# A change to a kernel

A Trainium2 kernel in Tile for eight cores. Each change is traced through the code before it is run; then its result is given, and at the end why.

## The inputs

From the reference program:

~~~python
D_MODEL = 1024
BATCH = 1
SEQ = 512
DEPTH = 2
GRID_W = 64
CTX_LEN = 256
EPS = 1e-6
RNN_WIDTH = D_MODEL
RNN_BLOCKS = 16
RNN_BLOCK = RNN_WIDTH // RNN_BLOCKS
CONV_W = 4
CONV_PAD_L = 2
LRU_C = 8.0
SGU_WIDTH = D_MODEL
SGU_CHUNK = 128
SGU_GROUPS = 8
SGU_GROUP_CH = SGU_WIDTH // SGU_GROUPS
N_HEADS = 16
N_KV_HEADS = 4
Q_PER_KV = N_HEADS // N_KV_HEADS
HEAD_DIM = 64
D_ATTN = N_HEADS * HEAD_DIM
WINDOW = 128
ATT_BLOCK = 128
BAND = ATT_BLOCK + 2 * WINDOW
ATT_SCALE = HEAD_DIM ** -0.5
ROPE_BASE = 10000.0
ROPE_FREQS = HEAD_DIM // 4
N_BRANCH = 3
D_FF = 4 * D_MODEL
OFF_A = 0
OFF_B = OFF_A + RNN_WIDTH
OFF_Q = OFF_B + 2 * SGU_WIDTH
OFF_K = OFF_Q + D_ATTN
OFF_V = OFF_K + N_KV_HEADS * HEAD_DIM
OFF_G = OFF_V + N_KV_HEADS * HEAD_DIM
IN_WIDTH = OFF_G + N_BRANCH * D_MODEL
kernel_name = 'hybrid_prefix_diffusion_block'
_first_inputs = setup_float32
_narrow_inputs = setup_float32
~~~

The reference program's inputs, by name, type and shape, before any split over the cores:

~~~text
x: bfloat16 [1, 512, 1024]
c: bfloat16 [1, 1024]
ctx: bfloat16 [1, 256, 1024]
c_ctx: bfloat16 [1024]
w_mod: bfloat16 [2, 1024, 6144]
b_mod: bfloat16 [2, 6144]
g_norm1: bfloat16 [2, 1024]
w_in: bfloat16 [2, 1024, 7680]
conv_w: bfloat16 [2, 4, 1024]
conv_b: bfloat16 [2, 1024]
lru_wa: bfloat16 [2, 2, 16, 64, 64]
lru_ba: bfloat16 [2, 2, 1024]
lru_wx: bfloat16 [2, 2, 16, 64, 64]
lru_bx: bfloat16 [2, 2, 1024]
lru_lambda: bfloat16 [2, 2, 1024]
sgu_ln_g: bfloat16 [2, 1024]
sgu_ln_b: bfloat16 [2, 1024]
sgu_w: bfloat16 [2, 8, 128, 128]
sgu_b: bfloat16 [2, 8, 128]
q_norm_g: bfloat16 [2, 64]
k_norm_g: bfloat16 [2, 64]
sink: bfloat16 [2, 16]
w_branch: bfloat16 [2, 3, 1024, 1024]
w_out: bfloat16 [2, 1024, 1024]
g_norm2: bfloat16 [2, 1024]
w_ff1: bfloat16 [2, 1024, 4096]
w_ff2: bfloat16 [2, 4096, 1024]
~~~

## The kernel

This version passes the check below. Parts that the changes do not touch are left out, as marked.

~~~python
import math
import numpy as np
import ml_dtypes
import concourse.bass as bass
import concourse.tile as tile
from concourse import mybir
BF = mybir.dt.bfloat16
F32 = mybir.dt.float32
I32 = mybir.dt.int32
ACT = mybir.ActivationFunctionType
ALU = mybir.AluOpType
AX = mybir.AxisListType
CORES = ("core_a", "core_b", "hbm")
GROUPS = [list(range(8))]
D = 1024
EPS = 1e-6
# ... lines 17 to 42 left out
def _rope_tables():
    rows = 8
# ... lines 45 to 54 left out
def _consts():
    ident = np.eye(128, dtype=np.float32)
# ... lines 57 to 68 left out
def _sel16():
    k, ii = np.arange(16) // 2, np.arange(16) % 2
# ... lines 71 to 74 left out
class Seq:
    def __init__(self, name, n):
        self.name, self.n, self.nt = name, n, n // 128
class Tok:
    def __init__(self, name, seq, off, xi):
        self.name, self.seq, self.off, self.xi = name, seq, off, xi
        self.sl = slice(off, off + 256)
def kernel(tc, ins, outs):
    nc = tc.nc
    out = outs[0]
    V, S, P, T = nc.vector, nc.scalar, nc.gpsimd, nc.tensor
    SY = nc.sync
    X = Seq("x", 512)
    C = Seq("c", 256)
    X0, X1, TC = Tok("x0", X, 0, 0), Tok("x1", X, 256, 0), Tok("c", C, 0, 1)
# ... lines 90 to 95 left out
    def phase(name):
        p = S.preload_act_table_set(name)
        for i in ph["ins"] + ([ph["pre"]] if ph["pre"] is not None else []):
            tc.add_manual_dep(p.ins, i.name, order_only, reason="act table")
        ph["pre"], ph["ins"] = p.ins, []
    def actf(o, i, f, **k):
        r = S.activation(o, i, f, **k)
        if f in TABLED:
            tc.add_manual_dep(r.ins, ph["pre"].name, order_only, reason="act table")
            ph["ins"].append(r.ins)
        return r
    def bcast(o, i, sname, **k):
        with tc.collective(replica_groups=GROUPS, shared_outs=[o], sems=1, stream=sname) as cc:
            (r,) = cc.sems
            inc = cc.remote_dma_broadcast_einops(o, i, remote_sem=r, **k)
            cc.wait_inc(r, inc, acquire=[o])
    def rscatter(o, i, sname, pat):
        with tc.collective(replica_groups=GROUPS, shared_outs=[o], shared_ins=[i], sems=1, stream=sname) as cc:
            (r,) = cc.sems
            inc = cc.remote_dma_broadcast_einops(o, i, remote_sem=r, reduce=pat, op=ALU.add)
            cc.wait_inc(r, inc, acquire=[o], acquire_for_writing=[i])
    with (
# ... lines 118 to 122 left out
        tc.psum_pool(name="mmp", bufs=4) as mmp,
        tc.psum_pool(name="lgp", bufs=2) as lgp,
    ):
        def mmt():
            return mmp.tile([128, 512], F32, name="mm")
        def trt():
            return mmt()[:].bitcast(BF)
        cc2 = cst.tile([128, 2], BF, name="cc2")
        SY.dma_start(out=cc2[:, 0:1], in_=ins["c"][0].rearrange("(p o) -> p o", o=1))
        SY.dma_start(out=cc2[:, 1:2], in_=ins["c_ctx"][:].rearrange("(p o) -> p o", o=1))
        sync_dep = mybir.DependencyInfo(mybir.DependencyClass.Sync, mybir.DependencyReason.DATA)
        paced = []
        def bulk(dst, src, after=None):
            d = SY.dma_start(out=dst, in_=src)
            if len(paced) > 2:
                tc.add_manual_dep(d.ins, paced[-3].name, sync_dep, reason="pace")
            if after is not None:
                tc.add_manual_dep(d.ins, after.name, sync_dep, reason="pace")
            paced.append(d.ins)
            return d
        wmA = act.tile([128, 2 * D], BF, name="P4", bufs=3)
        bulk(wmA[:], ins["w_mod"][0, :, 0:2 * D])
        xin = {}
        for tk in (TC, X0, X1):
            t = act.tile([128, 256], BF, name=f"dl{tk.name}")
            src = ins["ctx"][0, :, :] if tk is TC else ins["x"][0, bass.ds(pid * 32 + tk.off, 32), :]
            SY.dma_start(out=t[:], in_=src.rearrange("p (q n) -> (p q) n", q=4))
            xin[tk] = t
        ctab = cst.tile([128, 1024], BF, name="ctab")
        SY.dma_start(out=ctab[:], in_=nc.inline_tensor(_consts(), name="ctabd")[:])
# ... lines 153 to 162 stand in the diff
        sel16 = cst.tile([16, 512], BF, name="sel16")
        bd = cst.tile([128, 8, 128], BF, name="bd")
# ... lines 165 to 177 stand in the diff
                    for l in range(2):
                        SY.dma_start(out=bdv[h * 64:h * 64 + 64, l, :, w, h * 64:h * 64 + 64],
                                     in_=ins[nm][l, :, h].rearrange("d i j -> i d j"))
        def load_consts3():
            SY.dma_start(out=brow[:, 0:128], in_=ins["q_norm_g"][:].rearrange("(o l) c -> o (l c)", o=1))
            SY.dma_start(out=brow[:, 128:256], in_=ins["k_norm_g"][:].rearrange("(o l) c -> o (l c)", o=1))
            SY.dma_start(out=brow[:, 256:512], in_=ins["sgu_ln_b"][:].rearrange("(o l) c -> o (l c)", o=1))
            SY.dma_start(out=brow[:, 512:516], in_=ins["sink"][:].rearrange("(o l) c -> o (l c)", o=1))
            SY.dma_start(out=brow[:, 516:772], in_=ins["sgu_b"][:].rearrange("l o c -> o (l c)"))
            SY.dma_start(out=swr[:], in_=ins["sgu_w"][:, 0].rearrange("l p q -> p l q"))
            SY.dma_start(out=sel16[:], in_=nc.inline_tensor(_sel16(), name="sel16d")[:])
        def load_win(l):
            w = ins["w_in"]
            wtok = wts.tile([128, 8, 384], BF, name="wtok")
            wch = wts.tile([128, 5, 8, 128], BF, name="wch")
# ... lines 193 to 200 stand in the diff
                load_consts2()
            ld(wtok[:, :, 0:128], pid * 128 + 3072, 128)
            ld(wtok[:, :, 256:384], pid * 128 + 2048, 128)
            if l == 0:
                load_consts3()
            ld(wch[:, 1], pid * 128 + 1024, 128)
            for b in range(3):
                ld(wch[:, 2 + b], pid * 128 + 4608 + 1024 * b, 128)
            return wtok, wch
        def load_rest(l):
            wb = wts.tile([128, 3, 8, 128], BF, name="wb")
            for b in range(3):
                bulk(wb[:, b], ins["w_branch"][l, b].rearrange("(k p) c -> p k c", p=128))
            wo = wts.tile([128, D], BF, name="wo")
            bulk(wo[:], ins["w_out"][l])
            f1 = wts.tile([128, 8, 512], BF, name="f1")
            bulk(f1[:], ins["w_ff1"][l].rearrange("(k p) c -> p k c", p=128))
            f2 = wts.tile([128, 4, D], BF, name="f2")
            bulk(f2[:], ins["w_ff2"][l].rearrange("(k p) c -> p k c", p=128))
# ... lines 220 to 222 left out
        epst = cst.tile([128, 1], F32, name="epst")
        V.memset(epst[:], EPS)
        tiny = cst.tile([128, 1], F32, name="tiny")
        V.memset(tiny[:], 1e-18)
        lnh = cst.tile([128, 1], F32, name="lnh")
        V.memset(lnh[:], math.log(0.5))
        mods = [{}, {}]
        colt = cst.tile([128, 128], F32, name="colt")
        bcol, gcol = colt[:, 0:96], colt[:, 96:128]
        def mod_part(l, w0, nw, wsrc):
# ... lines 233 to 241 left out
            def finish():
# ... lines 243 to 246 left out
                for i in range(nw):
# ... lines 248 to 252 left out
                    if w in (2, 5):
                        mb = modp.tile([128, 16], BF, name="mb", bufs=2)
                        V.tensor_copy(mb[:], mv.rearrange("p k i -> p (k i)"))
                        pt = trt()
# ... lines 257 to 268 left out
        def sumsq(tk, src):
            jk = wk.tile([128, 256], F32, name="jk")
            ss = wk.tile([128, 1], F32, name="ss", bufs=3)
# ... lines 272 to 286 left out
        def norm_ag(tk, A, B, dgr=None):
            if dgr is None:
                dgr = rstd_of(tk)
            pt = mmt()
            for hf in range(2):
                T.matmul(pt[:, hf * 128:(hf + 1) * 128], xr[tk][:, hf * 128:(hf + 1) * 128], dgr[:], start=True, stop=True)
            pv = pt[:, 0:256].rearrange("p (h q t) -> p q h t", h=2, q=4)
            tm = wk.tile([128, 8, 32], F32, name="tm")
            hs = act.tile([128, 8, 32], BF, name=f"hs{tk.name}")
            bc = lambda a: a[:, :, tk.xi:tk.xi + 1].to_broadcast([128, 8, 32])
            V.tensor_tensor(tm[:].rearrange("p (q h) t -> p q h t", h=2), pv, bc(A).rearrange("p (q h) t -> p q h t", h=2), ALU.mult)
            V.tensor_tensor(hs[:], tm[:], bc(B), ALU.add)
            sq = tk.seq
            if tk.off == 0:
                hTs[sq] = act.tile([128, 8, sq.n], BF, name=f"hT{sq.name}")
            hT = hTs[sq]
            bcast(hT[:, :, tk.sl].rearrange("p k (r t) -> p k r t", r=8), hs[:], tk.name, repeat="R p k t -> S p k R t")
        phase(GSET)
        cf = cst.tile([128, 2], F32, name="cf")
        ct = cst.tile([128, 2], F32, name="ct")
        c4 = cst.tile([128, 4], BF, name="c4")
        with tc.manual_schedule(engines=MAN):
            actf(ct[:], cc2[:], ACT.Tanh, scale=0.5)
            V.tensor_scalar(ct[:], ct[:], 0.5, 0.5, ALU.mult, ALU.add)
            V.tensor_tensor(cf[:], ct[:], cc2[:], ALU.mult)
            V.tensor_copy(c4[:, 0:2], cf[:])
            V.tensor_tensor(c4[:, 2:4], cf[:], c4[:, 0:2], ALU.subtract)
            phase(NSET)
            fin0 = mod_part(0, 0, 2, lambda w: (wmA, w))
            dgrs = {}
            sss = {}
            for tk in (TC, X0, X1):
                sss[tk] = sumsq(tk, xin[tk])
                xr[tk] = act.tile([128, 256], F32, name=f"xr{tk.name}")
                V.tensor_copy(xr[tk][:], xin[tk][:])
# ... lines 322 to 341 stand in the diff
            t1 = cst.tile([128, 4], F32, name="t1")
# ... lines 343 to 362 stand in the diff
        lnb = cst.tile([128, 2, 128], BF, name="lnb")
        def consts_late():
            ps = mmt()
            T.matmul(ps[:], ones[0:1, :], brow[:, 0:512], start=True, stop=True)
            for l in range(2):
                for i in range(2):
                    V.tensor_scalar(qkgf[:, l, i], ps[:, l * 64:l * 64 + 64], 0.125, None, ALU.mult)
                V.tensor_copy(qkgf[:, l, 2], ps[:, 128 + l * 64:192 + l * 64])
            V.tensor_copy(lnb[:].rearrange("p l c -> p (l c)"), ps[:, 256:512])
            pt = trt()
            for l in range(2):
                T.transpose(pt[:, l * 128:(l + 1) * 128], swr[:, l, :], ident)
            V.tensor_copy(swt[:].rearrange("p l c -> p (l c)"), pt[:, 0:256])
            ps = mmt()
            for l in range(2):
                T.matmul(ps[:, l * 128:(l + 1) * 128], lnb[:, l, :], swt[:, l, :], start=True, stop=False)
                T.matmul(ps[:, l * 128:(l + 1) * 128], ones[0:1, :], brow[:, 516 + l * 128:644 + l * 128], start=False, stop=True)
            V.tensor_copy(sgc[:].rearrange("p l c -> p (l c)"), ps[:, 0:256])
        rc = [None, None]
        rs = [None, None]
        def rope_tab(l, E):
            rcl = cst.tile([128, 4, 3, 64], F32, name="rcl")
            rt = wk.tile([128, 2, 4, 64], F32, name="rt", bufs=1)
            SY.dma_start(out=rt[:].rearrange("p a t d -> p (a t d)"), in_=rtd[:])
            rsl = cst.tile([128, 4, 3, 64], F32, name="rsl")
            gs = cst.tile([128, 3, 64], F32, name="gs")
            fv = lambda a: a.rearrange("p i (a h f) -> p (i a) h f", a=2, h=2)
            E.tensor_copy(fv(gs[:]), fv(qkgf[:, l])[:, :, ::-1, :])
            bt = lambda i: rt[:, i].unsqueeze(2).to_broadcast([128, 4, 3, 64])
            bg = lambda a: a.unsqueeze(1).to_broadcast([128, 4, 3, 64])
            E.tensor_tensor(rcl[:], bt(0), bg(qkgf[:, l]), ALU.mult)
            E.tensor_tensor(rsl[:], bt(1), bg(gs[:]), ALU.mult)
            rc[l], rs[l] = rcl, rsl
# ... lines 396 to 400 left out
        def new_r(s, full):
            r = {"full": full}
            r["qk"] = act.tile([128, s.nt, 3, 64], F32, name=f"qk{s.name}")
            r["v"] = act.tile([128, s.nt, 64], BF, name=f"v{s.name}")
            if full:
# ... lines 406 to 408 left out
                r["ug"] = act.tile([128, s.n], BF, name=f"ug{s.name}")
            return r
        def sect(s, i):
            ps = mmt()
            hT = hTs[s]
            for h in range(s.n // 256):
                for k in range(8):
                    T.matmul(ps[:, h * 256:(h + 1) * 256], W["wch"][:, i, k, :], hT[:, k, h * 256:(h + 1) * 256], start=k == 0, stop=k == 7)
            return ps[:, 0:s.n]
        def tok(s, r, t):
            ps = mmt()
            lo, hi = (0, 384) if r["full"] else (128, 256)
# ... lines 421 to 430 left out
        def rnn_a(s):
            ps = sect(s, 0)
            V.tensor_copy(xap[s][:, 2:2 + s.n], ps)
        def rnn_conv(l, s, r):
            n = s.n
            ps = mmt()
            for k in range(4):
                T.matmul(ps[:, 0:n], dg[:, l * 4 + k, :], xap[s][:, k:k + n], start=k == 0, stop=k == 3)
            r["xc"] = act.tile([128, n], BF, name=f"xc{s.name}")
            V.tensor_scalar(r["xc"][:], ps[:, 0:n], prm[:, 8 + l:9 + l], None, ALU.add)
            r["Ta"] = act.tile([128, 2, n], F32, name=f"Ta{s.name}")
            rt4 = act.tile([128, 4, 2, n], BF, name=f"Bc{s.name}")
            for i, x in enumerate(("th", "Tx", "a2", "h")):
                r[x] = rt4[:, i]
# ... lines 445 to 453 left out
        def rnn_p(s, r):
            for d in range(2):
                V.scalar_tensor_tensor(r["Tx"][:, d], r["Tx"][:, d], 1.0, r["xc"][:], ALU.add, ALU.mult)
        def rnn_exp(l, s, r):
            for d in range(2):
                i = l * 2 + d
                actf(r["Ta"][:, d], r["Ta"][:, d], ACT.Exp, bias=c1[:, i:i + 1], scale=c1[:, i:i + 1])
                P.tensor_tensor(r["a2"][:, d], r["Ta"][:, d], r["Ta"][:, d], ALU.mult)
        def rnn_mid(l, s, r):
            th = r["th"]
            for d in range(2):
                V.scalar_tensor_tensor(th[:, d], r["a2"][:, d], 1.0, th[:, d], ALU.add, ALU.mult)
                actf(th[:, d], th[:, d], ACT.Ln, bias=tiny[:])
                actf(th[:, d], th[:, d], ACT.Exp, bias=lnh[:], scale=0.5)
        def rnn_scan(l, s, r, h0, need_y=True):
# ... lines 469 to 476 left out
            if need_y:
                r["ya"] = act.tile([128, n], BF, name=f"ya{s.name}")
                V.tensor_tensor(r["ya"][:], r["h"][:, 0], r["h"][:, 1], ALU.add)
# ... lines 480 to 488 left out
        def sgu_rstd(s, r):
            nt = s.nt
            ma = r["ma"]
            sm = wk.tile([128, nt, 2], F32, name=f"sm{s.name}")
            V.tensor_reduce(sm[:], ma[:].rearrange("p r (t c) -> p t c r", c=2), AX.X, ALU.add)
            mq = wk.tile([128, nt, 8], F32, name=f"mq{s.name}")
            mvw = ma[:].rearrange("p r (t c) -> p t c r", c=2)[:, :, 0, :]
            V.tensor_tensor(mq[:], mvw, mvw, ALU.mult)
            s2 = wk.tile([128, nt], F32, name=f"s2{s.name}")
            V.tensor_reduce(s2[:], mq[:], AX.X, ALU.add)
            mu = wk.tile([128, nt], F32, name=f"mu{s.name}")
            V.tensor_scalar(mu[:], sm[:, :, 0], 0.125, None, ALU.mult)
            V.tensor_tensor(s2[:], s2[:], sm[:, :, 1], ALU.add)
            m2 = wk.tile([128, nt], F32, name=f"m2{s.name}")
            V.tensor_tensor(m2[:], mu[:], mu[:], ALU.mult)
            V.scalar_tensor_tensor(s2[:], s2[:], 0.125, m2[:], ALU.mult, ALU.subtract)
            actf(s2[:], s2[:], ACT.Ln, bias=epst[:])
            actf(s2[:], s2[:], ACT.Exp, scale=-0.5)
            r["mu"], r["rs"] = mu, s2
        def sgu(l, s, r):
            nt = s.nt
            vn = wk.tile([128, nt, 128], BF, name=f"vn{s.name}", bufs=1)
            ps = mmt()
            for t in range(nt):
                V.tensor_scalar(vn[:, t], r["vg"][:, t], r["mu"][:, t:t + 1], r["rs"][:, t:t + 1], ALU.subtract, ALU.mult)
                T.matmul(ps[:, t * 128:(t + 1) * 128], vn[:, t], swt[:, l, :], start=True, stop=True)
            mx = wk.tile([128, nt, 128], BF, name=f"mx{s.name}", bufs=1)
            V.scalar_tensor_tensor(mx[:], ps[:, 0:s.n].rearrange("p (t c) -> p t c", t=nt), prm[:, 22 + l:23 + l],
                                   sgc[:, l, :].unsqueeze(1).to_broadcast([128, nt, 128]), ALU.mult, ALU.add)
# ... lines 518 to 533 stand in the diff
            qk = r["qk"]
            sq = wk.tile([128, 2, 3, 64], F32, name="sq", bufs=2)
            P.tensor_tensor(sq[:, :, lo:3, :], qk[:, t0:t1, lo:3, :], qk[:, t0:t1, lo:3, :], ALU.mult)
            if s is X:
                sw = wk.tile([128, 384], F32, name="sw", bufs=2)
                fv = lambda a: a.rearrange("p (g h f) -> p g h f", h=2, f=16)
                qf = qk[:, t0:t1].rearrange("p t a d -> p (t a d)")
# ... lines 541 to 563 stand in the diff
            nt, qb = t1 - t0, r["qb", t0]
            if t0 == 0:
                r["kT"] = act.tile([128, s.n], BF, name=f"kT{s.name}")
                r["qT"] = act.tile([128, s.n], BF, name=f"qT{s.name}")
            pt = trt()
            for i in range(nt):
                T.transpose(pt[:, i * 128:(i + 1) * 128], qb[:, i, 128:256], ident)
                if r["full"]:
                    T.transpose(pt[:, 256 + i * 128:384 + i * 128], qb[:, i, 0:128], ident)
            cs = slice(t0 * 128, t1 * 128)
            V.tensor_copy(r["kT"][:, cs], pt[:, 0:nt * 128])
            if r["full"]:
                S.copy(r["qT"][:, cs], pt[:, 256:256 + nt * 128])
        class Unit:
            def __init__(u, l, s, r, rcx, b, h, yc):
                u.l, u.s, u.r, u.rcx, u.b, u.h, u.yc = l, s, r, rcx, b, h, yc
                u.tiles = [t for t in (b - 1, b, b + 1) if 0 <= t < 4] if s is X else []
                u.w = 256 + 128 * len(u.tiles)
            def logits(u):
                hp = slice(u.h * 64, u.h * 64 + 64)
# ... lines 584 to 586 left out
                T.matmul(lg[:, 0:256], q, u.rcx["kT"][hp, 0:256], start=True, stop=True)
                for i, t in enumerate(u.tiles):
                    cs = slice(256 + i * 128, 384 + i * 128)
                    T.matmul(lg[:, cs], q, u.r["kT"][hp, t * 128:(t + 1) * 128], start=True, stop=t == b)
                    if t != b:
                        T.matmul(lg[:, cs], ident, mleft if t < b else mright, start=False, stop=True)
                so = 512 + u.l * 2 + u.h
                T.matmul(lg[:, w:w + 1], ones[0:1, :], brow[:, so:so + 1], start=True, stop=True)
                nm = wk.tile([128, 1], F32, name="nm", bufs=4)
                V.tensor_reduce(nm[:], lg[:, 0:w + 1], AX.X, ALU.max, negate=True)
                u.pb = wk.tile([128, 641], BF, name="pb", bufs=2)
                u.den = wk.tile([128, 1], F32, name="den", bufs=4)
                actf(u.pb[:, 0:w + 1], lg[:, 0:w + 1], ACT.Exp, bias=nm[:], accum_out=u.den[:])
            def trans(u):
                pt = trt()
                w = u.w
                for i in range(w // 128):
# ... lines 604 to 613 stand in the diff
                    blk["yt"] = wk.tile([128, 128], BF, name="yt")
                po, yt, hs = blk["po"], blk["yt"], slice(u.h * 64, u.h * 64 + 64)
                nk = u.w // 128
                for i in range(nk):
                    vv = u.rcx["v"][:, i] if i < 2 else u.r["v"][:, u.tiles[i - 2]]
                    T.matmul(po[:, hs], u.pT[:, i * 128:(i + 1) * 128], vv, start=i == 0, stop=i == nk - 1)
                if u.h == 0:
                    S.activation(yt[:, hs], po[:, hs], ACT.Copy, scale=u.den[:])
                else:
                    V.tensor_scalar(yt[:, hs], po[:, hs], u.den[:], None, ALU.mult)
            def fin(u, blk):
# ... lines 625 to 655 stand in the diff
            return ya
        def gates(s, r, b):
            ps = sect(s, 2 + b)
            actf(r["G"][:, b], ps, ACT.Tanh, scale=0.5)
        def merge_ab(s, r, yga, ygb):
            acc, t0 = r["Ta"][:, 0], r["Ta"][:, 1]
            for b, (yg, dst) in enumerate(((yga, acc), (ygb, t0))):
                ps = mmt()
                for k in range(8):
                    T.matmul(ps[:, 0:s.n], W["wb"][:, b, k, :], yg[:, k, :], start=k == 0, stop=k == 7)
                V.scalar_tensor_tensor(dst, r["G"][:, b], 1.0, ps[:, 0:s.n], ALU.add, ALU.mult)
            P.tensor_tensor(acc, acc, t0, ALU.add)
            return acc
        def reduce_add(tk, part, G):
            dl = act.tile([128, 256], BF, name=f"dl{tk.name}")
            rscatter(dl[:], part[:].rearrange("p t (q n) -> p (t q) n", q=4), tk.name, "R (S p) u n -> S (p u) n")
            tmp = wk.tile([128, 256], F32, name="jk")
            V.tensor_tensor(tmp[:], dl[:], G[:, tk.xi], ALU.mult)
            V.tensor_tensor(xr[tk][:], xr[tk][:], tmp[:], ALU.add)
        def merge(l, tk, r, acc, ygc):
            ps = mmt()
            for k in range(8):
                T.matmul(ps[:, 0:256], W["wb"][:, 2, k, :], ygc[:, k, tk.sl], start=k == 0, stop=k == 7)
            tb = wk.tile([128, 256], F32, name="tb", bufs=2)
            V.scalar_tensor_tensor(tb[:], r["G"][:, 2, tk.sl], 1.0, ps[:, 0:256], ALU.add, ALU.mult)
            m = act.tile([128, 2, 8, 16], BF, name="m", bufs=2)
            vw = lambda a: a.rearrange("c (s p j) -> c s j p", s=8, p=16)
            V.tensor_tensor(m[:].rearrange("c j s p -> c s j p"), vw(acc[:, tk.sl]), vw(tb[:]), ALU.add)
            part = act.tile([128, 2, D], BF, name="P4", bufs=3)
            for j in range(2):
                for hf in range(2):
# ... lines 687 to 690 left out
                    else:
                        V.tensor_scalar(part[:, j, hf * 512:(hf + 1) * 512], ps[:], 0.5, None, ALU.mult)
            reduce_add(tk, part, mods[l][2])
        def ffn(l, tk):
            hT = hTs[tk.seq]
            ff = act.tile([128, 4, 2, 8, 16], BF, name="ff", bufs=2)
            for i in range(4):
                ps = mmt()
                for k in range(8):
                    T.matmul(ps[:, 0:256], W["f1"][:, k, i * 128:(i + 1) * 128], hT[:, k, tk.sl], start=k == 0, stop=k == 7)
                rl = wk.tile([128, 256], BF, name="rl")
                S.activation(rl[:], ps[:, 0:256], ACT.Relu)
                vw = rl[:].rearrange("c (s p j) -> c s j p", s=8, p=16)
                V.tensor_tensor(ff[:, i].rearrange("c j s p -> c s j p"), vw, vw, ALU.mult)
            part = act.tile([128, 2, D], BF, name="P4", bufs=3)
            for j in range(2):
                for hf in range(2):
                    ps = mmt()
                    for k in range(4):
                        T.matmul(ps[:], ff[:, k, j].rearrange("c s p -> c (s p)"), W["f2"][:, k, hf * 512:(hf + 1) * 512], start=k == 0, stop=k == 3)
                    if hf:
                        S.copy(part[:, j, hf * 512:(hf + 1) * 512], ps[:])
                    else:
                        V.tensor_copy(part[:, j, hf * 512:(hf + 1) * 512], ps[:])
            reduce_add(tk, part, mods[l][5])
        for l in range(2):
            last = l == 1
            toks = (X0, X1) if last else (X0, X1, TC)
            if last:
                for tk in (X0, X1, TC):
# ... lines 721 to 742 stand in the diff
                    bulk(wmA1[:], ins["w_mod"][1, :, 0:2 * D])
                    wmB1 = wts.tile([128, 4 * D], BF, name="f2")
                    bulk(wmB1[:], ins["w_mod"][1, :, 2 * D:6 * D])
                    tok(X, rx, 0)
# ... lines 747 to 822 stand in the diff
            for tk in toks:
                ffn(l, tk)
            if not last:
# ... lines 826 to 832 stand in the diff
            fin = act.tile([128, 8, 256], BF, name=nm)
            bcast(fin[:], xo[:], tk.name, repeat="R p n -> S p R n")
            ov = out[0, tk.sl, :].rearrange("(r p) (q n) -> (p q) r n", r=8, q=4)
            SY.dma_start(out=ov, in_=fin[:])
~~~

## The check

Each version is built for the chip and then run in the instruction-level simulator with its race detector on. The run must end, and the outputs must be finite and agree with the reference within bounds. A version can fail by a data race, a semaphore race, a deadlock, NaN or inf, wrong values, a read of memory that it has not written, or a refusal by the build. The simulator fills memory that was never written with NaN and refuses most reads of bytes that still belong to an earlier tile. Tile gives a tile its slot at its first write; tiles of one tag take their slots in the order in which the code first writes them, while other ready work may be reordered; a deadlock over slots is found when the kernel is built.

## Change 1, to the kernel above

~~~diff
--- before.py
+++ after.py
@@ -153,10 +153,6 @@
         ident, mleft, mright, ones = ctab[:, 0:128], ctab[:, 128:256], ctab[:, 256:384], ctab[:, 384:512]
         cft = ctab[:, 512:1024].bitcast(F32)
         sel4, msum = cft[:, 0:128], cft[:, 128:256]
-        rows = cst.tile([128, 128], BF, name="rows")
-        SY.dma_start(out=rows[0:96, :], in_=ins["b_mod"][:].rearrange("l (k c) -> (l k) c", c=128))
-        SY.dma_start(out=rows[96:112, :], in_=ins["g_norm1"][:].rearrange("l (k c) -> (l k) c", k=8))
-        SY.dma_start(out=rows[112:128, :], in_=ins["g_norm2"][:].rearrange("l (k c) -> (l k) c", k=8))
         prow = cst.tile([24, 128], BF, name="prow")
         brow = cst.tile([1, 772], BF, name="brow")
         swr = cst.tile([128, 2, 128], BF, name="swr")
@@ -165,13 +161,16 @@
         P.memset(bd[:], 0.0)
         bdv = bd[:].rearrange("p (l d w) c -> p l d w c", l=2, d=2)
         rtd = nc.inline_tensor(_rope_tables(), name="ropetab")
-        def load_consts1():
-            SY.dma_start(out=prow[18:22, :], in_=ins["lru_lambda"][:].rearrange("l k c -> (l k) c"))
-            SY.dma_start(out=prow[0:8, :], in_=ins["conv_w"][:].rearrange("l k c -> (l k) c"))
-            SY.dma_start(out=prow[8:10, :], in_=ins["conv_b"][:])
-            SY.dma_start(out=prow[10:14, :], in_=ins["lru_ba"][:].rearrange("l k c -> (l k) c"))
-            SY.dma_start(out=prow[14:18, :], in_=ins["lru_bx"][:].rearrange("l k c -> (l k) c"))
-            SY.dma_start(out=prow[22:24, :], in_=ins["sgu_ln_g"][:])
+        SY.dma_start(out=prow[18:22, :], in_=ins["lru_lambda"][:].rearrange("l k c -> (l k) c"))
+        SY.dma_start(out=prow[0:8, :], in_=ins["conv_w"][:].rearrange("l k c -> (l k) c"))
+        SY.dma_start(out=prow[8:10, :], in_=ins["conv_b"][:])
+        SY.dma_start(out=prow[10:14, :], in_=ins["lru_ba"][:].rearrange("l k c -> (l k) c"))
+        SY.dma_start(out=prow[14:18, :], in_=ins["lru_bx"][:].rearrange("l k c -> (l k) c"))
+        SY.dma_start(out=prow[22:24, :], in_=ins["sgu_ln_g"][:])
+        rows = cst.tile([128, 128], BF, name="rows")
+        SY.dma_start(out=rows[0:96, :], in_=ins["b_mod"][:].rearrange("l (k c) -> (l k) c", c=128))
+        SY.dma_start(out=rows[96:112, :], in_=ins["g_norm1"][:].rearrange("l (k c) -> (l k) c", k=8))
+        SY.dma_start(out=rows[112:128, :], in_=ins["g_norm2"][:].rearrange("l (k c) -> (l k) c", k=8))
         def load_consts2():
             for w, nm in enumerate(("lru_wa", "lru_wx")):
                 for h in range(2):
@@ -193,8 +192,6 @@
             def ld(dst, off, n):
                 bulk(dst, w[l, :, bass.ds(off, n)].rearrange("(k p) c -> p k c", p=128))
             ld(wch[:, 0], pid * 128, 128)
-            if l == 0:
-                load_consts1()
             ld(wtok[:, :, 128:192], (pid // 2) * 64 + 4096, 64)
             ld(wtok[:, :, 192:256], (pid // 2) * 64 + 4352, 64)
             if l == 0:
@@ -322,20 +319,9 @@
             for tk in (TC, X0, X1):
                 dgrs[tk] = rstd2(sss[tk])
             pst = trt()
-            T.transpose(pst[:, 0:128], rows[:], ident)
-            V.tensor_copy(colt[:], pst[:, 0:128])
-            fin0()
-            for tk in (TC, X0, X1):
-                norm_ag(tk, mods[0][1], mods[0][0], dgrs[tk])
-            pst = trt()
             T.transpose(pst[:, 0:24], prow[:], ident[0:24, 0:24])
             prm = cst.tile([128, 24], F32, name="prm")
             V.tensor_copy(prm[:], pst[:, 0:24])
-            dg = cst.tile([128, 8, 128], BF, name="dg")
-            for i in range(8):
-                V.tensor_scalar(dg[:, i, :], ident, prm[:, i:i + 1], None, ALU.mult)
-            hb = cst.tile([128, 8], F32, name="hb")
-            V.tensor_scalar(hb[:], prm[:, 10:18], 0.5, None, ALU.mult)
             sp = cst.tile([128, 4], F32, name="sp")
             z = cst.tile([128, 4], F32, name="z")
             w1 = cst.tile([128, 4], F32, name="w1")
@@ -343,20 +329,34 @@
             V.tensor_scalar(z[:], prm[:, 18:22], -1.0, None, ALU.mult)
             V.tensor_tensor(z[:], z[:], prm[:, 18:22], ALU.min)
             actf(z[:], z[:], ACT.Exp)
+            pst = trt()
+            T.transpose(pst[:, 0:128], rows[:], ident)
+            V.tensor_copy(colt[:], pst[:, 0:128])
             V.tensor_scalar(w1[:], z[:], 1.0, None, ALU.add)
             actf(sp[:], w1[:], ACT.Ln)
-        V.tensor_scalar(t1[:], w1[:], -1.0, 1e-9, ALU.add, ALU.max)
-        V.reciprocal(t1[:], t1[:])
-        V.tensor_tensor(t1[:], t1[:], z[:], ALU.mult)
-        V.tensor_tensor(sp[:], sp[:], t1[:], ALU.mult)
-        V.scalar_tensor_tensor(t1[:], w1[:], 1.0, z[:], ALU.is_equal, ALU.mult)
-        V.tensor_tensor(sp[:], sp[:], t1[:], ALU.add)
-        V.tensor_scalar(t1[:], prm[:, 18:22], -1.0, 0.0, ALU.mult, ALU.max)
-        V.tensor_tensor(sp[:], sp[:], t1[:], ALU.add)
-        c1 = cst.tile([128, 4], F32, name="c1")
-        n1 = cst.tile([128, 4], F32, name="n1")
-        V.tensor_scalar(c1[:], sp[:], -4.0, None, ALU.mult)
-        V.tensor_scalar(n1[:], sp[:], 4.0, None, ALU.mult)
+            hb = cst.tile([128, 8], F32, name="hb")
+            V.tensor_scalar(hb[:], prm[:, 10:18], 0.5, None, ALU.mult)
+            dg = cst.tile([128, 8, 128], BF, name="dg")
+            c1 = cst.tile([128, 4], F32, name="c1")
+            n1 = cst.tile([128, 4], F32, name="n1")
+            fin0()
+            for tk in (TC, X0, X1):
+                norm_ag(tk, mods[0][1], mods[0][0], dgrs[tk])
+            for i in range(4):
+                V.tensor_scalar(dg[:, i, :], ident, prm[:, i:i + 1], None, ALU.mult)
+        def consts_sp():
+            V.tensor_scalar(t1[:], w1[:], -1.0, 1e-9, ALU.add, ALU.max)
+            V.reciprocal(t1[:], t1[:])
+            V.tensor_tensor(t1[:], t1[:], z[:], ALU.mult)
+            V.tensor_tensor(sp[:], sp[:], t1[:], ALU.mult)
+            V.scalar_tensor_tensor(t1[:], w1[:], 1.0, z[:], ALU.is_equal, ALU.mult)
+            V.tensor_tensor(sp[:], sp[:], t1[:], ALU.add)
+            V.tensor_scalar(t1[:], prm[:, 18:22], -1.0, 0.0, ALU.mult, ALU.max)
+            V.tensor_tensor(sp[:], sp[:], t1[:], ALU.add)
+            V.tensor_scalar(c1[:], sp[:], -4.0, None, ALU.mult)
+            V.tensor_scalar(n1[:], sp[:], 4.0, None, ALU.mult)
+            for i in range(4, 8):
+                V.tensor_scalar(dg[:, i, :], ident, prm[:, i:i + 1], None, ALU.mult)
         swt = cst.tile([128, 2, 128], BF, name="swt")
         sgc = cst.tile([128, 2, 128], F32, name="sgc")
         qkgf = cst.tile([128, 2, 3, 64], F32, name="qkgf")
@@ -518,16 +518,6 @@
             yb = act.tile([128, s.n], BF, name=f"yb{s.name}")
             V.tensor_tensor(yb[:], mx[:].rearrange("p t c -> p (t c)"), r["ug"][:], ALU.mult)
             return yb
-        def rsqrt_newton(x, shape, name):
-            y = wk.tile(shape, F32, name=name + "y")
-            t = wk.tile(shape, F32, name=name + "t")
-            V.tensor_scalar(y[:].bitcast(I32), x.bitcast(I32), 1, None, ALU.logical_shift_right)
-            V.tensor_scalar(y[:].bitcast(I32), y[:].bitcast(I32), -1.0, 1597463007.0, ALU.mult, ALU.add)
-            for _ in range(3):
-                V.tensor_tensor(t[:], y[:], y[:], ALU.mult)
-                V.scalar_tensor_tensor(t[:], t[:], -0.5, x, ALU.mult, ALU.mult)
-                V.scalar_tensor_tensor(y[:], t[:], 1.5, y[:], ALU.add, ALU.mult)
-            return y
         def qk_sq(l, s, r, t0, t1):
             lo = 0 if r["full"] else 2
             nt = t1 - t0
@@ -541,23 +531,28 @@
                 P.tensor_tensor(fv(sw[:]), fv(qf)[:, :, ::-1, :], fv(rs[l][:, t0:t1].rearrange("p t a d -> p (t a d)")), ALU.mult)
                 r["sw", t0] = sw
             r["sq", t0] = sq
-        def qk_prep(l, s, r, t0, t1):
+        def qk_ss(s, r, t0, t1):
             lo = 0 if r["full"] else 2
-            m, nt, qk, sq = 3 - lo, t1 - t0, r["qk"], r["sq", t0]
+            m = 3 - lo
+            if t0 == 0:
+                r["ss"] = wk.tile([128, s.nt, m], F32, name=f"qs{s.name}{m}", bufs=1)
+            V.tensor_reduce(r["ss"][:, t0:t1], r["sq", t0][:, :, lo:3, :], AX.X, ALU.add)
+        def qk_ln(r):
+            ss = r["ss"]
+            actf(ss[:], ss[:], ACT.Ln, bias=epst[:], scale=1.0 / 64)
+            actf(ss[:], ss[:], ACT.Exp, scale=-0.5)
+        def qk_rope(l, s, r, t0, t1):
+            lo = 0 if r["full"] else 2
+            m, nt, qk = 3 - lo, t1 - t0, r["qk"]
             qs = qk[:, t0:t1, lo:3, :]
             qb = wk.tile([128, nt, 256], BF, name="qb", bufs=2)
             if s is X:
                 V.tensor_tensor(qs, qs, rc[l][:, t0:t1], ALU.mult)
+                V.tensor_tensor(qs, qs, r["sw", t0][:].rearrange("p (t a d) -> p t a d", t=2, a=3), ALU.add)
             else:
                 V.tensor_tensor(qs, qs, qkgf[:, l, lo:3, :].unsqueeze(1).to_broadcast([128, nt, m, 64]), ALU.mult)
-            ss = wk.tile([128, nt, m], F32, name=f"qs{m}")
-            V.tensor_reduce(ss[:], sq[:, :, lo:3, :], AX.X, ALU.add)
-            V.tensor_scalar(ss[:], ss[:], 1.0 / 64, EPS, ALU.mult, ALU.add)
-            y = rsqrt_newton(ss[:], [128, nt, m], f"rq{m}")
-            if s is X:
-                V.tensor_tensor(qs, qs, r["sw", t0][:].rearrange("p (t a d) -> p t a d", t=2, a=3), ALU.add)
             V.tensor_tensor(qb[:, :, lo * 64:192].rearrange("p t (a d) -> p t a d", d=64), qs,
-                            y[:].unsqueeze(3).to_broadcast([128, nt, m, 64]), ALU.mult)
+                            r["ss"][:, t0:t1].unsqueeze(3).to_broadcast([128, nt, m, 64]), ALU.mult)
             V.tensor_copy(qb[:, :, 192:256], qb[:, :, 128:192])
             r["qb", t0] = qb
         def qk_tr(l, s, r, t0, t1):
@@ -604,10 +599,7 @@
                     T.transpose(pt[:, i * 128:(i + 1) * 128], u.pb[:, i * 128:(i + 1) * 128], ident)
                 u.pT = wk.tile([128, 640], BF, name="pT", bufs=3)
                 V.reciprocal(u.den[:], u.den[:])
-                if u.h:
-                    S.copy(u.pT[:, 0:w], pt[:, 0:w])
-                else:
-                    V.tensor_copy(u.pT[:, 0:w], pt[:, 0:w])
+                S.copy(u.pT[:, 0:w], pt[:, 0:w])
             def pv(u, blk):
                 if u.h == 0:
                     blk["po"] = mmt()
@@ -625,31 +617,29 @@
                 pt = trt()
                 T.transpose(pt[:, 0:128], blk["yt"][:], ident)
                 V.tensor_copy(u.yc[:, u.b * 128:(u.b + 1) * 128], pt[:, 0:128])
-        def attention(l, s, r, rcx, fillers):
-            yc = act.tile([128, s.n], BF, name=f"yc{s.name}")
-            yg = act.tile([128, 8, s.n], BF, name=f"Bc{s.name}")
-            us = [Unit(l, s, r, rcx, b, h, yc) for b in range(s.nt) for h in range(2)]
-            blks = [{} for _ in range(s.nt)]
-            def done(i):
-                u = us[i]
-                u.pv(blks[u.b])
-                if u.h:
-                    u.fin(blks[u.b])
-                    if u.b % 2:
-                        cs = slice((u.b - 1) * 128, (u.b + 1) * 128)
-                        bcast(yg[:, :, cs], yc[:, cs], f"y{s.name}", repeat="R p t -> S p R t")
-            us[0].logits()
-            us[1].logits()
-            for i in range(len(us)):
-                us[i].trans()
-                if i + 2 < len(us):
-                    us[i + 2].logits()
-                if i in fillers:
-                    fillers[i]()
-                if i:
-                    done(i - 1)
-            done(len(us) - 1)
-            return yg
+        class Att:
+            def __init__(a, l, s, r, rcx):
+                a.yc = act.tile([128, s.n], BF, name=f"yc{s.name}")
+                a.us = [Unit(l, s, r, rcx, b, h, a.yc) for b in range(s.nt) for h in range(2)]
+                a.blks = [{} for _ in range(s.nt)]
+                a.s, a.yg = s, None
+            def L(a, *ii):
+                for i in ii:
+                    a.us[i].logits()
+            def R(a, *ii):
+                for i in ii:
+                    a.us[i].trans()
+            def D(a, *ii):
+                for i in ii:
+                    u = a.us[i]
+                    u.pv(a.blks[u.b])
+                    if u.h:
+                        u.fin(a.blks[u.b])
+            def gather(a, hf):
+                if a.yg is None:
+                    a.yg = act.tile([128, 8, a.s.n], BF, name=f"Bc{a.s.name}")
+                cs = slice(hf * 256, hf * 256 + 256)
+                bcast(a.yg[:, :, cs], a.yc[:, cs], f"y{a.s.name}", repeat="R p t -> S p R t")
         def gather_y(s, y, nm):
             ya = act.tile([128, 8, s.n], BF, name=f"B{nm}{s.name}")
             bcast(ya[:], y[:], f"y{s.name}", repeat="R p t -> S p R t")
@@ -721,22 +711,25 @@
                     norm_ag(tk, mods[l][1], mods[l][0])
             phase(GSET)
             rx, rk = new_r(X, True), new_r(C, not last)
+            def usect(s, r):
+                ps = sect(s, 1)
+                actf(r["ug"][:], ps, ACT.Gelu_apprx_tanh)
             with tc.manual_schedule(engines=MAN):
                 if not last:
                     rnn_a(C)
+                    rnn_a(X)
                     rnn_conv(l, C, rk)
-                    rnn_a(X)
+                    consts_sp()
+                    rnn_conv(l, X, rx)
                     rnn_gate(l, C, rk, 0)
-                    rnn_conv(l, X, rx)
                     rnn_gate(l, C, rk, 1)
                     rnn_gate(l, X, rx, 0)
                     rnn_gate(l, X, rx, 1)
-                    consts_late()
-                    rope_tab(0, V)
                     tok(C, rk, 0)
                     tok(C, rk, 1)
                     sgu_stats(C, rk)
-                    rnn_p(C, rk)
+                    consts_late()
+                    rope_tab(0, V)
                     wmB = wts.tile([128, 4 * D], BF, name="f1")
                     bulk(wmB[:], ins["w_mod"][0, :, 2 * D:6 * D])
                     wmA1 = act.tile([128, 2 * D], BF, name="P4", bufs=3)
@@ -747,76 +740,115 @@
                     tok(X, rx, 1)
                     qk_sq(l, C, rk, 0, 2)
                     qk_sq(l, X, rx, 0, 2)
+                    usect(C, rk)
+                    usect(X, rx)
+                    rnn_p(C, rk)
                     tok(X, rx, 2)
                     tok(X, rx, 3)
-                    qk_prep(l, C, rk, 0, 2)
+                    qk_sq(l, X, rx, 2, 4)
                     sgu_stats(X, rx)
-                    qk_sq(l, X, rx, 2, 4)
                 else:
+                    rope_tab(1, V)
                     rnn_a(X)
                     tok(X, rx, 0)
                     rnn_conv(l, X, rx)
                     tok(X, rx, 1)
+                    qk_sq(l, X, rx, 0, 2)
                     rnn_gate(l, X, rx, 0)
-                    qk_sq(l, X, rx, 0, 2)
                     tok(X, rx, 2)
                     rnn_gate(l, X, rx, 1)
                     tok(X, rx, 3)
                     qk_sq(l, X, rx, 2, 4)
                     sgu_stats(X, rx)
                     rnn_a(C)
+                    usect(X, rx)
                     tok(C, rk, 0)
                     tok(C, rk, 1)
+                    rnn_conv(l, C, rk)
                     qk_sq(l, C, rk, 0, 2)
-                    rnn_conv(l, C, rk)
                     rnn_gate(l, C, rk, 0)
                     rnn_gate(l, C, rk, 1)
                     rnn_p(C, rk)
-                for s, r in (((C, rk),) if not last else ()) + ((X, rx),):
-                    ps = sect(s, 1)
-                    actf(r["ug"][:], ps, ACT.Gelu_apprx_tanh)
                 phase(NSET)
+                qk_ss(C, rk, 0, 2)
+                qk_ss(X, rx, 0, 2)
+                qk_ss(X, rx, 2, 4)
+                qk_ln(rk)
+                qk_ln(rx)
                 rnn_exp(l, C, rk)
-                qk_prep(l, X, rx, 0, 2)
-                rnn_mid(l, C, rk)
-                rnn_exp(l, X, rx)
-                if last:
-                    qk_prep(l, C, rk, 0, 2)
+                qk_rope(l, C, rk, 0, 2)
+                qk_rope(l, X, rx, 0, 2)
                 qk_tr(l, C, rk, 0, 2)
                 qk_tr(l, X, rx, 0, 2)
+                rnn_exp(l, X, rx)
+                ax = Att(l, X, rx, rk)
+                ax.L(0, 1)
+                rnn_mid(l, C, rk)
+                h0 = rnn_scan(l, C, rk, (0.0, 0.0), need_y=not last)
+                ax.R(0)
+                rnn_p(X, rx)
+                rnn_mid(l, X, rx)
+                ax.R(1)
+                qk_rope(l, X, rx, 2, 4)
+                ax.D(0)
+                qk_tr(l, X, rx, 2, 4)
                 if not last:
                     fin0b = mod_part(0, 2, 4, lambda w: (wmB, w - 2))
-                h0 = rnn_scan(l, C, rk, (0.0, 0.0), need_y=not last)
-                rnn_p(X, rx)
-                rnn_mid(l, X, rx)
+                ax.L(2)
+                rnn_scan(l, X, rx, h0)
+                yax = gather_y(X, rx["ya"], "a")
+                ax.D(1)
+                ax.R(2)
+                ax.L(3)
                 sgu_rstd(X, rx)
+                ax.R(3)
+                ax.D(2)
                 if not last:
                     sgu_rstd(C, rk)
-                rnn_scan(l, X, rx, h0)
-                yax = gather_y(X, rx["ya"], "a")
-                qk_prep(l, X, rx, 2, 4)
-                qk_tr(l, X, rx, 2, 4)
-                ybx = gather_y(X, sgu(l, X, rx), "b")
-                if not last:
                     fin1 = mod_part(1, 0, 6, lambda w: (wmA1, w) if w < 2 else (wmB1, w - 2))
                     W["wb"], W["wo"], W["f1"], W["f2"] = load_rest(0)
+                ybx = gather_y(X, sgu(l, X, rx), "b")
+                ax.D(3)
+                ax.gather(0)
                 phase(ESET)
-                ycx = attention(l, X, rx, rk, {1: lambda: gates(X, rx, 0), 3: lambda: gates(X, rx, 1), 5: lambda: gates(X, rx, 2)})
+                ax.L(4)
+                gates(X, rx, 0)
+                ax.L(5)
+                ax.R(4)
+                gates(X, rx, 1)
+                ax.R(5)
+                ax.D(4)
+                ax.L(6)
+                ax.D(5)
+                ax.L(7)
+                ax.R(6)
+                gates(X, rx, 2)
                 acx = merge_ab(X, rx, yax, ybx)
+                ax.R(7)
+                ax.D(6, 7)
+                ax.gather(1)
                 if not last:
                     fin0b()
+                merge(l, X0, rx, acx, ax.yg)
+                if not last:
                     yac = gather_y(C, rk["ya"], "a")
                     ybc = gather_y(C, sgu(l, C, rk), "b")
+                    ac = Att(l, C, rk, rk)
+                    ac.L(0, 1)
                     for b in range(3):
                         gates(C, rk, b)
-                    merge(l, X0, rx, acx, ycx)
-                    ycc = attention(l, C, rk, rk, {})
-                    merge(l, X1, rx, acx, ycx)
+                    ac.R(0)
+                    ac.L(2)
+                    ac.R(1)
+                    ac.L(3)
+                merge(l, X1, rx, acx, ax.yg)
+                if not last:
+                    ac.D(0, 1)
+                    ac.R(2, 3)
+                    ac.D(2, 3)
+                    ac.gather(0)
                     acc = merge_ab(C, rk, yac, ybc)
-                    merge(l, TC, rk, acc, ycc)
-                else:
-                    merge(l, X0, rx, acx, ycx)
-                    merge(l, X1, rx, acx, ycx)
+                    merge(l, TC, rk, acc, ac.yg)
             phase(NSET)
             for tk in toks:
                 norm_ag(tk, mods[l][4], mods[l][3])
@@ -826,7 +858,6 @@
                 W["wtok"], W["wch"] = load_win(1)
                 W["wb"], W["wo"], W["f1"], W["f2"] = load_rest(1)
                 fin1()
-                rope_tab(1, P)
         for tk, nm in ((X0, "Bax"), (X1, "Bbx")):
             xo = act.tile([128, 256], BF, name=f"dl{tk.name}")
             V.tensor_copy(xo[:], xr[tk][:])
~~~

### Trace

1. Hunks in order.
   - `rows` and its three DMAs move after the `prow` DMAs.
   - `load_consts1` becomes inline code, and its call in `load_win` goes.
   - The `prow` transpose, `prm`, `z`, `w1` and `sp` now come before `fin0()`. `dg` is split 0..3 and 4..7, and the `sp`, `c1`, `n1` tail becomes `consts_sp`.
   - `rsqrt_newton` and `qk_prep` become `qk_ss`, `qk_ln` and `qk_rope`, with a new tag `qs{s.name}{m}`, bufs=1.
   - `trans` always copies with `S.copy`.
   - `attention` becomes `Att` with L, R, D and gather. Tags `yc`, `Bc`, `pb`, `pT`, `den`, `mm` and `lg` are touched.
   - The layer body is reordered: `qk_sq`, `qk_ss`, `rope_tab`, `usect`, attention steps, `mod_part`, merges. `rope_tab(1, P)` becomes `rope_tab(1, V)` at the head of layer 1.

2. Is every row of `prow` written before `T.transpose(pst[:, 0:24], prow[:], ...)`? The rows are 0:8, 8:10, 10:14, 14:18, 18:22 and 22:24, which is all 24. `rows` gets 0:96, 96:112 and 112:128, all 128. The DMAs precede the transposes in code, so the tracked dependencies carry their completion waits. Closed.

3. Who writes `dg`, `c1`, `n1` and `hb` before they are read? `rnn_conv(l, C, rk)` in layer 0 reads `dg[:, l * 4 + k, :]`, indices 0..3, filled in the prologue. Indices 4..7 are filled by `consts_sp()`, and layer 1 reads them later. `c1` is written in `consts_sp()`, before `rnn_exp`. `hb` is written in the prologue. `z`, `w1` and `sp` are complete before `consts_sp` reads them. Closed.

4. Is `ss` fully written before `qk_ln`? For X, `qk_ss` writes `[:, 0:2]` and `[:, 2:4]` of a `[128, 4, m]` tile, and for C `[:, 0:2]` of `[128, 2, m]`. Both precede `qk_ln`. Ln of ss/64 + eps followed by Exp with scale -0.5 is the same inverse root that `rsqrt_newton` computed. In layer 1 C has `full` False, so lo = 2, m = 1, and the reduce input `[:, :, 2:3, :]` gives `[128, 2, 1]`. Shapes agree.

5. Tag `sq`, bufs=2, layer 0. The writes on GpSimd come in the order C(0,2), X(0,2), X(2,4).
   - sq#1 = C takes slot 0, sq#2 = X01 takes slot 1, and sq#3 = X23 needs a released slot.
   - Its reader list per tile is one instruction: `V.tensor_reduce(r["ss"][:, t0:t1], r["sq", t0][...])` in `qk_ss`.
   - Vector order is `qk_ss(C)`, `qk_ss(X,0,2)`, `qk_ss(X,2,4)`. `qk_ss(C)` needs only sq#1, so it runs and frees slot 0. GpSimd then writes sq#3, and the third reduce follows.
   - Does any earlier Vector line need later GpSimd work? The printed one between (`rnn_p`) does not; most of the body of `tok` and the body of `sgu_stats` are left out. Layer 0 closes on the printed lines.

6. Tag `sq`, layer 1. The `else` branch writes `qk_sq(l, X, rx, 0, 2)`, `qk_sq(l, X, rx, 2, 4)`, then `qk_sq(l, C, rk, 0, 2)`.
   - sq#4 = X01 and sq#5 = X23 fill both slots, once the layer 0 tiles are released. sq#6 = C needs slot release of sq#4 or sq#5.
   - The only readers of sq#4 and sq#5 are `qk_ss(X, rx, 0, 2)` and `qk_ss(X, rx, 2, 4)`.
   - After `phase(NSET)` the order, shared by both layers, is `qk_ss(C, rk, 0, 2)` first, then the two X calls.
   - `qk_ss(C)` on Vector reads sq#6, which GpSimd has not written. GpSimd waits for a slot that only `qk_ss(X, rx, 0, 2)` frees. That reduce stands behind `qk_ss(C)` on Vector.
   - The cycle is: Vector `qk_ss(C)` → GpSimd write of sq#6 → slot release → Vector `qk_ss(X,0,2)` → Vector `qk_ss(C)`.

7. Can something break that cycle?
   - Could the tiles have separate slots? All use `name="sq", bufs=2` and the same shape, so there are two slots.
   - Could sq#6 be written before sq#4 or sq#5? Tiles of one tag are first written in code order, so no.
   - Could Vector take the X reduce first? The block stands in `with tc.manual_schedule(engines=MAN)`, whose name and placement say that the listed engines keep code order. The definition of `MAN` is in left-out lines. If Vector were absent from it, ready work could be reordered and the cycle would open. The fine interleaving of Vector work written inside the block makes it likely that Vector is listed.
   - How did the old code pass with three squares pending in layer 1? There `qk_prep(l, X, rx, 0, 2)` came first on Vector after the squares and read sq#4, freeing a slot for C; `qk_prep(l, C, rk, 0, 2)` came later. The new C-first order removes exactly that release.

8. `sw`, bufs=2: only the X calls write it, two per layer, read in `qk_rope`. The layer 1 tiles reuse slots whose layer 0 readers are long issued. Closed.

9. Attention slots, X. `pb` has 2 slots: L0, L1, R0, R1, L2, R2, L3, R3, and later L4, L5, R4, R5, L6, L7, R6, R7. At most two are open at once. `pT` has 3 slots: R0, R1 before D0 and D1, then R2, R3, D2, D3; at most two open. `den` has 4 slots, and three at most are open. For C: L0, L1, R0, L2, R1, L3, so `pb` again holds two and `den` holds four. Closed.

10. `Bc` tag. `rt4` holds `th`, `Tx`, `a2`, `h`; `yg` is created in `gather`, after `rnn_scan` of X, and for C after the X scan has used `h0`. The release precedes the new write. The second half is gathered before any `merge`. Closed.

11. `mm` slots. `po` from D(0) stays open over `qk_tr` and `mod_part(0, 2, 4, ...)` until D(1), and from D(2) over `mod_part(1, 0, 6, ...)` and `sgu` until D(3). The four-deep pool keeps one slot for `po`; how many tiles `mod_part` holds until `finish` is in left-out lines, so nothing is concluded.

12. `S.copy(u.pT[:, 0:w], pt[:, 0:w])` reads PSUM and writes SBUF bf16 on ScalarE. By the Trainium skill's PSUM page, ScalarE may read PSUM at any dtype. Legal.

13. Weighing. Operands, constants, and attention slots close. The `sq` order in layer 1 forms a cycle of two slots, one GpSimd write and two Vector reduces, independent of timing as long as Vector keeps code order. A cycle over slots is found when the kernel is built, ahead of any value or race check. The forecast is a deadlock; the residual doubt is the unseen `MAN` list.

Verdict before the run: it deadlocks (chance of passing: 6 in 100).

### Result

The version deadlocked.

~~~text
concourse.bass_interp.DeadlockException: Deadlock detected!
Tile sq_2077 (needed by I-2078, InstTensorTensor from kernel.py::526) is waiting for a slot of tag 'sq' (without tag= or offset=, a tile's tag is its name) of pool 'wk' (bufs=2); all of that tag's slots are held by sq_1961, sq_2009.
If the tiles on a line above must be live at the same time, raise bufs= for their tag or give some of them another tag.
Core 0, ins I-2097, InstTensorReduce from kernel.py::539 deadlocked waiting for instruction I-2078, InstTensorTensor from kernel.py::526 to complete in instruction I-2097
Core 0, ins I-2099, InstTensorReduce from kernel.py::539 deadlocked waiting for instruction I-2097, InstTensorReduce from kernel.py::539 to start in instruction I-2099
Core 0, ins I-2100, InstTensorReduce from kernel.py::539 deadlocked waiting for instruction I-2099, InstTensorReduce from kernel.py::539 to start in instruction I-2100
Core 0, ins I-2101, InstActivation from kernel.py::102 deadlocked waiting for instruction I-2097, InstTensorReduce from kernel.py::539 to complete in instruction I-2101
Core 0, ins I-2102, InstActivation from kernel.py::102 deadlocked waiting for instruction I-2101, InstActivation from kernel.py::102 to complete in instruction I-2102
Core 0, ins I-2103, InstActivation from kernel.py::102 deadlocked waiting for instruction I-2099, InstTensorReduce from kernel.py::539 to complete in instruction I-2103
Core 0, ins I-2103, InstActivation from kernel.py::102 deadlocked waiting for instruction I-2102, InstActivation from kernel.py::102 to start in instruction I-2103
Core 0, ins I-2104, InstActivation from kernels/tile_own_86
~~~

## Trying a fix

Step 6 found it: sq_2077 is layer 1's C square, sq_1961 and sq_2009 are the X squares, I-2097 is the C reduce, and I-2099 and I-2100 are the X reduces behind it. The X reduces must precede C's; reordering them needs no third buffer.

~~~diff
--- before.py
+++ after.py
@@ -771,7 +771,7 @@
                     rnn_p(C, rk)
                 phase(NSET)
-                qk_ss(C, rk, 0, 2)
                 qk_ss(X, rx, 0, 2)
                 qk_ss(X, rx, 2, 4)
+                qk_ss(C, rk, 0, 2)
                 qk_ln(rk)
                 qk_ln(rx)
~~~

In layer 1 the first X reduce reads a written square and frees a slot for C, whose reduce now comes last. In layer 0 the same reduce frees a slot for the third square, so that order closes too. No space is added and no arithmetic changes. The remaining risk is a fault later in layer 1 or a race that the deadlock hid; the stuck instructions shown, in a cut message, all belong to layer 1. Chance of passing: 83 in 100.

The patched version passed the check.

The run confirms that the new order builds and passes the check; the patched version was not run on a chip. The patch cures the fault for the check. It gives up C's lead in layer 0, where `qk_ln(rk)` now also waits behind both X reduces. "The X reduces must precede C's" is too strong: `qk_ss(X, rx, 0, 2)` alone ahead of C's reduce would free the slot.

## Why change 1 failed

The deciding rule comes from the message: a tile waits until a slot of its tag is free. Under `manual_schedule` a reduce also cannot start before the one ahead of it on Vector. Before the change, `qk_prep(l, X, rx, 0, 2)` read the first X square ahead of C's `qk_prep` in layer 1, which freed a slot for C's square.

On a chip. The build stops while the instructions are being ordered, so no program exists and nothing reaches a chip.

The trace in hindsight. The forecast was right, and by the real cause. Step 6 decided it, and step 7 named what protected the earlier kernel.

Step 6 is false in one phrase, "a slot that only `qk_ss(X, rx, 0, 2)` frees": `qk_ss(X, rx, 2, 4)` would free the other slot, though both stand behind C's reduce. Step 9 miscounts `den` for X: `D(0)` precedes `L(2)` and `D(1)` precedes `L(3)`, and the second half keeps the same pattern, so at most two are open, not three; the slots still suffice.

Step 7 rested on the left-out definition of `MAN`. The message settles it for Vector, because I-2099 waits for I-2097 "to start". Step 11 rested on the left-out body of `mod_part`, and step 5 left the bodies of `tok` and `sgu_stats` open. The patched version keeps those calls and passed the check.

To carry over. When a change moves the readers of a rotating tag under a manual schedule, list first writes and last reads per layer: with `bufs=2` and three tiles, one of the first two needs all its readers free to run before the third tile is written. None of them may stand behind a reader of the third tile on an engine that keeps code order, directly or through another wait.
